# A change to a kernel

A Trainium2 kernel in raw Bass. Each change is traced through the code before it is run; then its result is given, and at the end why.

## The inputs

From the reference program:

~~~python
D_MODEL = 1024
BATCH = 1
SEQ = 512
DEPTH = 1
MEM_LEN = 256
HG_HEADS = 4
HG_KEY_DIM = 128
HG_VAL_DIM = 128
HG_KW = HG_HEADS * HG_KEY_DIM
HG_VW = HG_HEADS * HG_VAL_DIM
HG_CHUNK = 64
ATT_Q_HEADS = 8
ATT_KV_HEADS = 2
ATT_GROUP = ATT_Q_HEADS // ATT_KV_HEADS
ATT_HEAD_DIM = 64
ATT_QW = ATT_Q_HEADS * ATT_HEAD_DIM
ATT_KVW = ATT_KV_HEADS * ATT_HEAD_DIM
WINDOW = 128
ATT_BLOCK = 128
ROPE_THETA = 500000.0
ROT_DIM = ATT_HEAD_DIM // 4
MEM_HEADS = 4
MEM_HEAD_DIM = D_MODEL // MEM_HEADS
D_FF = 2816
CONV_WIDTH = 3
NORM_EPS = 1e-6
IN_SPLITS = (HG_KW, HG_KW, HG_KW, HG_VW, HG_VW, ATT_QW, ATT_KVW, ATT_KVW, D_MODEL, D_MODEL)
IN_COLS = sum(IN_SPLITS)
SPLIT_IDX = [int(c) for c in np.cumsum(IN_SPLITS)[:-1]]
CHUNK = 64
Q_BLOCK = 128
EPS = 1e-6
MLA_HEADS = 8
MLA_NOPE = 64
MLA_ROPE = 32
MLA_V = 64
MLA_Q_RANK = 384
MLA_KV_RANK = 256
ROPE_BASE = 10000.0
MLA_WIDTH = MLA_HEADS * MLA_V
DSA_HEADS = 8
DSA_HEAD_DIM = 64
DSA_WIDTH = DSA_HEADS * DSA_HEAD_DIM
def setup_inputs(seed=0):
    out = dict(first_inputs(seed))
    for name, value in second_inputs(seed + 1).items():
        if name != "x":
            out[name + "_2"] = value
    return out
def setup_inputs(seed=0):
    import zlib
    import numpy as np
    out = dict(_drawn_inputs(seed))
    spreads = {}
    factors = {'norm_mix': 4.625,
     'lower_bounds': 3.299,
     'hg_norm': 6.87,
     'attn_sink': 8.0,
     'norm_mem': 8.0,
     'norm_mem_kv': 8.0,
     'norm_ffn': 3.68,
     'conv_b': 8.0,
     'final_norm': 2.766,
     'norm_g_2': 4.432,
     'g_q_lat_2': 8.0,
     'g_kv_lat_2': 8.0}
    for name, (base, spread) in spreads.items():
        noise = np.random.default_rng([zlib.crc32(name.encode()), seed]).standard_normal(out[name].shape)
        drawn = base * np.exp(spread * noise) if base else spread * noise
        out[name] = __import__('jax').numpy.asarray(drawn.astype(out[name].dtype))
    for name, factor in factors.items():
        out[name] = (out[name] * factor).astype(out[name].dtype)
    return out
~~~

## The kernel

This version passes the check below. Parts that the changes do not touch are left out, as marked.

~~~python
from contextlib import ExitStack
import numpy as np
import concourse.bass as bass
from concourse import mybir
F32, F32R, I32 = mybir.dt.float32, mybir.dt.float32r, mybir.dt.int32
ACT = mybir.ActivationFunctionType
ALU = mybir.AluOpType
AX = mybir.AxisListType
P = 128
S = 512
ST = S // P
D = 1024
DC = D // P
# ... lines 14 to 33 left out
IDX_HEADS = 8
IDX_SCALE = 32 ** -0.5
IDXW_SCALE = IDX_HEADS ** -0.5
TOPK = 128
REL_BUCKETS = 32
REL_MAX = 128
TOEP = 640
BLK = 8
RAW = 4
SPL = 2
# ... lines 44 to 53 left out
STREAM = [
    ("head0", HEAD), ("head1", HEAD), ("head2", HEAD), ("head3", HEAD), ("q_a", [1] * 4),
    ("q_turn", [0] * 2), ("k_a", [1]), ("q_turn2", [0] * 2), ("g_first", [1]), ("v_a", [1, 0]),
    ("k_turn", [0]), ("g_rest", [1] * 3),
# ... lines 58 to 65 stand in the diff
FIRST, ENDS = {}, []
_slots = 0
for _name, _need in STREAM:
    FIRST[_name] = len(ENDS)
    for _k in _need:
        _slots += _k
        ENDS.append(_slots)
SLOTS = -(-_slots // RAW) * RAW
def running(table):
    at, n = {}, 0
    for name, count in table:
        at[name] = n
        n += count
    return at, n
def q_turn(c):
# ... lines 81 to 83 left out
SPLIT, _ = running([("mix", DC), ("rec", 4), ("att", 4), ("merged", DC), ("memory", DC), ("mem", DC),
                    ("mem_out", DC), ("ffn", DC), ("hidden", FC), ("mix2", DC), ("q_lat", 3),
                    ("c_kv", 2), ("y_a", 4), ("y_b", 4), ("merged2", DC)])
NORMS = ["mix", "memory", "mem", "ffn", "final", "mix2", "q_lat", "c_kv", "out"]
CHUNKS = {n: {"q_lat": 3, "c_kv": 2}.get(n, DC) for n in NORMS}
# ... lines 89 to 95 stand in the diff
ROTATE, _ = running([("first", 5), ("second", 3)])
def band(i):
    return max(0, i - 1), min(ST, i + 2)
def causal(i):
    return 0, i + 1
KINDS = {
    "window": dict(heads=[0, 4, 1, 5, 2, 6, 3, 7], keys=band, per_round=8, banks=1, out="att", group=2),
    "memory": dict(heads=list(range(MEM_HEADS)), keys=lambda i: (0, 2), per_round=4, banks=2, out="mem_out", group=1),
    "mla": dict(heads=list(range(8)), keys=causal, per_round=8, banks=1, out="y_a", group=2),
# ... lines 105 to 142 left out
NORM_LAG = 1
VEC, VEC_COLS = running([
    ("norm_mix", 8), ("norm_mem", 8), ("norm_mem_kv", 8), ("norm_ffn", 8), ("final_norm", 8),
    ("norm_g_2", 8), ("final_g_2", 8), ("g_q_lat_2", 3), ("g_kv_lat_2", 2), ("hg_norm", 4),
# ... lines 147 to 153 stand in the diff
def build(nc, stream, xT, memT, pos, vecs, ident_d, const_r, const_a, const_d, sink_d, relb_d, gvec, x1_d, outT):
    with ExitStack() as ctx:
        def sem(name):
            return ctx.enter_context(nc.semaphore(name))
        top = [1152]
        def aligned(size=512):
            step = 128 if size >= 512 else 32
            return -(-top[0] // step) * step
        def place(name, shape, dt=F32, at=None):
            size = 4 * int(np.prod(shape[1:]))
            off = aligned(size) if at is None else at
            assert off + size <= 229344, (name, off + size)
            if at is None:
                top[0] = off + size
            return nc.alloc_sbuf_tensor_at(name, shape, dt, offset=off)
        hT0 = top[0]
        hT = place("hT", [P, DC, S])
        nH = place("nH", [P, DC, S], F32R)
        nL = place("nL", [P, DC, S], F32R)
        ring = place("ring", [P, RAW, BLK * P])
        wH = place("wH", [P, SPL, BLK * P], F32R)
        wL = place("wL", [P, SPL, BLK * P], F32R)
        ident = place("ident", [P, P])
# ... lines 177 to 218 left out
        top[0] = gla0
# ... lines 220 to 233 left out
        top[0] = OVER
# ... lines 235 to 247 left out
        top[0] = OVER
# ... lines 249 to 259 left out
        top[0] = OVER
        cD = place("cD", [P, COLS_D])
        selm = place("selm", [P, 9 * P])
        wtok = place("wtok", [P, ST, IDX_HEADS])
# ... lines 264 to 271 stand in the diff
        dx = place("dx", [P, 4, S])
        dPT = place("dPT", [P, 2, ST, S])
        d0 = top[0]
        top[0] = late0
        qlat = place("qlat", [P, 3, S])
        ckv = place("ckv", [P, 2, S])
        qlH = place("qlH", [P, 3, S], F32R)
        qlL = place("qlL", [P, 3, S], F32R)
        ckH = place("ckH", [P, 2, S], F32R)
        ckL = place("ckL", [P, 2, S], F32R)
        qi = place("qi", [P, 2, S], at=d0 + 4 * (4 + 2 + 4 + 2 + 4 + 4 + 6) * S)
        assert top[0] <= d0
        top[0] = d0
        qn = place("qn", [P, 4, S])
        qp = place("qp", [P, 2, S])
        kn = place("kn", [P, 4, S])
        kpz = place("kpz", [P, 2, S])
        vA = place("vA", [P, ST, S])
        za = place("za", [P, 4, S])
# ... lines 291 to 297 stand in the diff
        vB = place("vB", [P, ST, S], at=hT0)
        zb = place("zb", [P, 4, S], at=hT0 + 16 * S)
        top[0] = d0
        toep = place("toep", [P, 4, S])
# ... lines 302 to 304 left out
        sgD = place("sgD", [P, 2, S], at=rl0)
# ... lines 306 to 309 left out
        pair = [ctx.enter_context(nc.psum_tensor(f"pair{i}", [P, 2 * S], F32)) for i in range(4)]
        def bank(b):
            return pair[b // 2][:, S * (b % 2):S * (b % 2) + S]
# ... lines 313 to 321 left out
        def c_d(name, a, b):
            return cD[:, AT_D[name] + a:AT_D[name] + b]
        landed = [sem(f"landed{i}") for i in range(RAW)]
        high_done = sem("high_done")
        split_done = sem("split_done")
        multiplied = sem("multiplied")
        freed = [sem("freed0"), sem("freed1")]
        phase = sem("phase")
        ld_vec, ld_a, ld_pos, ld_mem, ld_d, ld_toep, st_gvec, st_out = (
            sem(n) for n in ("ld_vec", "ld_a", "ld_pos", "ld_mem", "ld_d", "ld_toep", "st_gvec", "st_out"))
        ones_set, borders, angle_s, angle_c, tables, lb_diff, lb_exp = (
            sem(n) for n in ("ones_set", "borders", "angle_s", "angle_c", "tables", "lb_diff", "lb_exp"))
        ld_late = [sem(f"ld_late{h}") for h in range(4)]
        ld_x = [sem(f"ld_input{i}") for i in range(DC // 2)]
        half_done = sem("half_done")
        ld_r, st_x1, ld_x1 = sem("ld_r"), sem("st_x1"), sem("ld_x1")
        dve_own = sem("dve_own")
        sq_made, sq_added, sum_done, std_made, r_made = (
            sem(n) for n in ("sq_made", "sq_added", "sum_done", "std_made", "r_made"))
        v_turned = sem("v_turned")
        nt_made, nh_made, nl_made = sem("nt_made"), sem("nh_made"), sem("nl_made")
        sg_made = sem("sg_made")
        x1_made, y_made = sem("x1_made"), sem("y_made")
        rot_done, rot_used, rotated = sem("rot_done"), sem("rot_used"), sem("rotated")
# ... lines 346 to 352 stand in the diff
        conv_made, fsg_made = sem("conv_made"), sem("fsg_made")
        a_sc, a_max, a_neg, a_exp, a_prob, a_turn, a_pt, a_pv = (
            sem("a_" + n) for n in ("sc", "max", "neg", "exp", "prob", "turn", "pt", "pv"))
        t_sc, t_relu, t_acc = sem("t_sc"), sem("t_relu"), sem("t_acc")
        gv_done, gv_out = sem("gv_done"), sem("gv_out")
        gains_made, eps_set, uh_made, ul_made = (sem(n) for n in ("gains_made", "eps_set", "uh_made", "ul_made"))
        def out_of_bank(eng, g):
            eng.wait_ge(freed[g % 2], g // 2 + 1)
        block = ctx.enter_context(nc.Block())
        @block.sync
        def _(sp):
            for c in range(0, DC, 2):
                sp.dma_start(hT[:, c:c + 2, :], xT[:, c:c + 2, :]).then_inc(ld_x[c // 2], 16)
            slots = stream.rearrange("(n r) p m -> n r p m", r=RAW)
            for r in range(RAW):
                if r == 1:
                    sp.wait_ge(ld_x[-1], 16)
                sp.dma_start(ring[:, r, :], slots[0, r]).then_inc(landed[r], 16)
            with sp.Fori(0, SLOTS // RAW - 1) as n:
                for r in range(RAW):
                    sp.wait_ge(split_done, RAW * n + r + 1)
                    sp.dma_start(ring[:, r, :], slots[n + 1, r]).then_inc(landed[r], 16)
        @block.gpsimd
        def _(pool):
            pool.memset(ones[:, :], 1.0).then_inc(ones_set, 1)
            pool.memset(tick[:, :], 0.0).then_inc(ones_set, 1)
            pool.wait_ge(ones_set, 2)
            def split(r, turn_, n, used):
                pool.wait_ge(landed[r], 16 * turn_)
                if used is not None:
                    pool.wait_ge(multiplied, used)
                pool.tensor_tensor(tick[:, 1:2], tick[:, 0:1], tick[:, 0:1], ALU.add).then_inc(high_done, 1)
                pool.tensor_scalar(wH[:, r % SPL, :], ring[:, r, :], 1.0, 0.0, ALU.mult, ALU.add).then_inc(high_done, 1)
                pool.wait_ge(high_done, 2 * n)
                pool.tensor_tensor(wL[:, r % SPL, :], ring[:, r, :], wH[:, r % SPL, :].bitcast(F32),
                                   ALU.subtract).then_inc(split_done, 1)
            for r in range(RAW):
                split(r, 1, r + 1, r - SPL + 1 if r >= SPL else None)
            with pool.Fori(1, SLOTS // RAW) as n:
                for r in range(RAW):
                    split(r, n + 1, RAW * n + r + 1, RAW * n + r - SPL + 1)
        @block.tensor
        def _(pe):
            mm = nc.tensor.matmul
            n_slot, n_phase = [0], [0]
            def past_phase():
                n_phase[0] += 1
# ... lines 400 to 403 left out
            def norm_sum(name, width=S):
                pe.wait_ge(sq_added, ADDED[name] + CHUNKS[name] - 1)
                if NORMS.index(name):
                    pe.wait_ge(std_made, NORMS.index(name))
                mm(bank(7)[:, :width], ones[:, :], sums[:, :width], start=True, stop=True).then_inc(sum_done, 1)
            def open_slot():
                r = n_slot[0] % SPL
                n_slot[0] += 1
                pe.wait_ge(split_done, n_slot[0])
# ... lines 413 to 425 left out
            def project(stage, c0, n, xs, width=S, inputs=None):
                for c in range(c0, c0 + n):
                    out = open_bank(FIRST[stage] + c)[:, :width]
                    for k, x in enumerate(xs):
                        if k % BLK == 0:
                            r = open_slot()
                        if inputs == "unscaled" and c == c0:
                            pe.wait_ge(ul_made, k + 1)
                        elif inputs is not None and c == c0:
                            pe.wait_ge(nl_made, SPLIT[inputs] + k + 1)
                        last = three(out, weight(r, k % BLK), x, k == 0, k == len(xs) - 1)
                        if k % BLK == BLK - 1 or k == len(xs) - 1:
                            last.then_inc(multiplied, 1)
            def turn_chunk(stage, raw, at, k, tiles=ST):
                out_of_bank(pe, FIRST[stage] + raw)
                out = open_bank(FIRST[stage] + at)
                for t in range(tiles):
                    cs = slice(P * t, P * t + P)
                    last = nc.tensor.transpose(out[:, cs], vraw[:, k % 2, cs], ident[:, :])
                last.then_inc(v_turned, 1)
# ... lines 446 to 451 left out
            def halves(stage, first, n_slots, k_n, xs, then=None):
                for s in range(n_slots):
                    g = FIRST[stage] + first(s)
                    r = open_slot()
                    for half in range(2):
                        out = open_bank(g + half)
                        for k in range(k_n):
                            last = three(out, weight(r, k_n * half + k), xs[k], k == 0, k == k_n - 1)
                        if half == 0:
                            last.then_inc(half_done, 1)
# ... lines 462 to 468 stand in the diff
                    out = open_bank(at)
# ... lines 470 to 476 stand in the diff
                    project(f"head{h}", j, 1, n_parts, inputs="mix" if h + j == 0 else None)
                else:
                    turn_chunk(f"head{h}", 3, 4, TURNED[f"head{h}"])
# ... lines 480 to 489 left out
            def recurrence(beside):
# ... lines 491 to 493 left out
                def turn_logs(h):
# ... lines 495 to 497 left out
                    for d in range(2):
                        for i in range(ST):
                            cs = slice(P * i, P * i + P)
                            last = nc.tensor.transpose(bank(2 + d)[:, cs], lf[:, d, cs], ident[:, :])
                    last.then_inc(lf_turned, 1)
                def cross_decays(h):
# ... lines 504 to 506 left out
                    for i in range(ST):
                        cs = slice(P * i, P * i + P)
# ... lines 509 to 526 left out
                def tile_scores(h, i):
# ... lines 528 to 531 left out
                    for l in range(LEVELS):
                        cs = slice(P * l, P * l + P)
                        mm(pair[3][:, cs], X[:, n % 2, 1, cs], X[:, n % 2, 0, cs], start=True, stop=True)
                    cs = slice(P * i, P * i + P)
                    if i == 0:
                        pe.wait_ge(k_made, h + 1)
                    mm(pair[3][:, P * LEVELS:], kfb[:, cs], qT[:, h, cs], start=True, stop=True).then_inc(sc_done, 1)
                def cross_scores(h):
# ... lines 540 to 542 left out
                    for j in range(ST):
                        if h and j == ST - 1:
                            pe.wait_ge(o_out, h)
                        out, cs, t = bank(2 + (j + 1) % ST), slice(P * j, P * j + P), j ^ 1
# ... lines 547 to 604 left out
            def attention(name, terms, value, probs, turned, beside=lambda s: None, tail=lambda n: None):
                kind = KINDS[name]
                units, u0, n, group = kind["units"], kind["first"], len(kind["units"]), kind["group"]
# ... lines 608 to 633 left out
                def weigh(js):
# ... lines 635 to 639 left out
                    for bk in range(banks):
                        out = bank(6 + (rnd % 2 if banks == 1 else bk))
                        for n_t, (t, qs) in enumerate(kind["serves"]):
                            for j in js:
                                w, rows = value(kind["heads"][j], t, bk)
# ... lines 645 to 687 left out
            n_parts = parts(nH, nL, DC)
# ... lines 689 to 722 left out
            def window_terms(h, i, keys):
                rows = slice(64 * (h // 4), 64 * (h // 4) + 64)
                return [(qa[rows, h % 4, P * i:P * i + P], ka[rows, keys])]
            def window_value(h, t, bk):
                rows = slice(64 * (h // 4), 64 * (h // 4) + 64)
                return va[:, t, rows], rows
            def rec_beside(s):
                if s == 0:
                    pe.wait_ge(nl_made, SPLIT["rec"] + 4)
# ... lines 732 to 750 left out
            pe.wait_ge(nl_made, SPLIT["memory"] + DC)
# ... lines 752 to 777 left out
            norm_sum("final")
            mm(bank(6), ones[:, :], sums2[:, :], start=True, stop=False)
            mm(bank(6), eps[:, :], sums[:, :], start=False, stop=True).then_inc(sum_done, 1)
            project("q_lat", 1, 2, u_parts)
            project("c_kv", 0, 2, u_parts)
            pe.wait_ge(ld_d, 32)
            rows = slice(0, REL_BUCKETS)
# ... lines 785 to 814 stand in the diff
                if stage == "v_b":
                    values(stage, j)
                else:
                    project(stage, j, 1, n_parts)
            def dsa_beside(s):
                for (stage, j), a, b in dsa_pieces(s):
                    if stage == "v_b":
# ... lines 822 to 831 left out
            def mla_terms(h, i, keys):
                qs = slice(P * i, P * i + P)
                rows = head_rows(h)
# ... lines 835 to 854 left out
        def _(act):
            A = nc.scalar.activation
# ... lines 857 to 869 left out
            def copy_out(stage, c, dst, cols=None, scale=1.0):
                b, free = product(stage, c)
                A(dst, b if cols is None else cols(b), ACT.Copy, scale=scale).then_inc(free, 1)
            def squares(name, x, ready, width=S, chunks=None):
                for c in range(CHUNKS[name]) if chunks is None else chunks:
# ... lines 875 to 881 left out
                    A(sq[:, a % 2, :width] if c else sums[:, :width], x[:, c, :], ACT.Square).then_inc(sq_made, 1)
# ... lines 883 to 888 left out
            def norm(name, x, ready):
                squares(name, x, ready)
                deviation(name)
            def raw_out(stage, at, k, width=S):
                copy_out(stage, at, vraw[:, k % 2, :width], lambda b: b[:, :width])
            def turned_out(stage, at, k, dst, width=S, scale=1.0, few=P):
                act.wait_ge(v_turned, k + 1)
                copy_out(stage, at, dst, lambda b: b[:, :width].rearrange("p (t k) -> p t k", k=P)[:, :, :few], scale)
# ... lines 897 to 909 left out
            def sigmoids(stage, chunks):
                for c in chunks:
                    b, _ = product(stage, c)
                    y = SILU[stage] + c
                    if c >= 2:
                        out_of_bank(act, FIRST[stage] + c - 2)
                    A(sgb[:, y % 2, :], b, ACT.Sigmoid).then_inc(sg_made, 1)
# ... lines 917 to 1038 left out
            def mix_out(stage, k, sg, before=None):
                if k % 4 < 2:
                    c, ring = 2 * (k // 4) + k % 4, sg.shape[1]
# ... lines 1042 to 1136 left out
            for j in range(FC):
# ... lines 1138 to 1140 left out
                A(sgb[:, j % 2, :], cv[:, j % 2, :], ACT.Sigmoid).then_inc(fsg_made, 1)
# ... lines 1142 to 1145 left out
            for c in range(DC):
                out_of_bank(act, FIRST["down"] + c)
                A(uH[:, c, :], hT[:, c, :], ACT.Copy, scale=g12[:, c:c + 1]).then_inc(uh_made, 1)
                for n, total in ((0, sums), (1, sums2)):
# ... lines 1150 to 1155 left out
                    A(sq[:, a % 2, :] if c else total[:, :], hT[:, c, :], ACT.Square,
                      scale=vcol("final_norm", c) if n else 1.0).then_inc(sq_made, 1)
            act.dma_start(cD[:, :], const_d).then_inc(ld_d, 16)
            act.dma_start(relb[:, :], relb_d).then_inc(ld_d, 16)
            act.wait_ge(sum_done, NORMS.index("mix2") + 1)
            A(std[:, :], bank(6), ACT.Sqrt, scale=1.0 / D, bias=EPS * EPS).then_inc(std_made, 1)
            act.wait_ge(r_made, NORMS.index("final") + 1)
            A(std[:, :], bank(7), ACT.Sqrt, scale=1.0 / D, bias=EPS).then_inc(std_made, 1)
# ... lines 1164 to 1198 stand in the diff
                for c in range(2):
                    raw_out("ukv_v", 4 * s + c, TURNED["ukv_v"] + 2 * s + c)
                for c in range(2):
                    h = 2 * s + c
                    turned_out("ukv_v", 4 * s + 2 + c, TURNED["ukv_v"] + h, vA[:, :, P * h:P * h + P])
            barrier()
            act.wait_ge(st_x1, 16)
            act.dma_start(gvec, gv[:, None, :].broadcast_to([8, P, TOEP])).then_inc(st_gvec, 16)
# ... lines 1207 to 1219 left out
            def load_bias(h, done):
                act.dma_start(toep[:, h % 4, :], bass.AP(gvec.tensor, h * P * TOEP + P - 1, [[TOEP - 1, P], [1, S]])).then_inc(done, 16)
# ... lines 1222 to 1233 left out
            act.dma_start(hT[:, :, :], x1_d).then_inc(ld_x1, 16)
            merge("b_mix", sgD, mg2H, "merged2", "a_mix")
            norm("out", hT, residual("out2"))
            for c in range(DC):
                act.wait_ge(y_made, c + 1)
                act.dma_start(outT[:, c, :], hT[:, c, :]).then_inc(st_out, 16)
            act.wait_ge(st_out, 16 * DC)
        @block.vector
        def _(dve):
# ... lines 1243 to 1256 left out
            def open_split(name, c, width=S):
                k = SPLIT[name] + c
                if k >= 2:
                    dve.wait_ge(nl_made, k - 1)
                return nt[:, k % 2, :width]
            def low(name, c, hi, lo, width=S):
                k = SPLIT[name] + c
                dve.wait_ge(nh_made, k + 1)
                V.tensor_tensor(lo[:, c, :], nt[:, k % 2, :width], hi[:, c, :].bitcast(F32),
                                ALU.subtract).then_inc(nl_made, 1)
            def accumulate(name, c, width=S):
# ... lines 1268 to 1271 left out
                V.tensor_tensor(sums[:, :width], sums[:, :width], sq[:, a % 2, :width], ALU.add).then_inc(sq_added, 1)
            def accumulate_all(name, width=S):
                for c in range(1, CHUNKS[name]):
                    accumulate(name, c, width)
            def inverse(name, width=S):
                i = NORMS.index(name)
                dve.wait_ge(std_made, i + 1)
                V.reciprocal(rstd[:, :width], std[:, :width]).then_inc(r_made, 1)
                dve.wait_ge(r_made, i + 1)
# ... lines 1281 to 1283 left out
            def norm(name, x, gain, hi, lo, width=S, beside=lambda c: None):
                chunks = CHUNKS[name]
                for c in range(chunks):
                    beside(c)
                    normed(open_split(name, c, width), x, gain, c, width).then_inc(nt_made, 1)
                    if c:
                        low(name, c - 1, hi, lo, width)
                low(name, chunks - 1, hi, lo, width)
            def silu(stage, chunks, dst, scale=None):
                for c in chunks:
                    dve.wait_ge(sg_made, SILU[stage] + c + 1)
                    b, free = product(stage, c)
                    sg = sgb[:, (SILU[stage] + c) % 2, :]
                    if scale is None:
                        V.tensor_tensor(dst[:, c, :], b, sg, ALU.mult).then_inc(free, 1)
# ... lines 1299 to 1310 stand in the diff
                    out_of_bank(dve, at)
                V.tensor_tensor(x, x, sgb[:, m % 2, :], ALU.add).then_inc(rotated, 1)
            def residual(stage, name, chunks=range(DC), after=lambda c: None):
                for c in chunks:
                    b, free = product(stage, c)
                    V.tensor_tensor(hT[:, c, :], b, hT[:, c, :], ALU.add).then_inc(free, 1)
# ... lines 1317 to 1338 left out
            def recurrence():
# ... lines 1340 to 1344 left out
                def keys(h):
# ... lines 1346 to 1349 left out
                    V.tensor_tensor(kfb[:, :], kk[:, 0, h, :], kk[:, 1, h, :], ALU.add).then_inc(k_made, 1)
# ... lines 1351 to 1361 left out
                def tile(h, i):
                    n, m = UNITS * h + 1 + i, ST * h + i
                    dve.wait_ge(exp_done, n + 1)
                    if m >= 2:
                        dve.wait_ge(sc_done, m - 1)
                    cs = slice(P * i, P * i + P)
                    for l in range(LEVELS):
                        c = 1 << l
                        def two(x):
                            return x.rearrange("p (b two c) -> p two b c", two=2, c=c)
                        ls, xs = slice(HALF * l, HALF * l + HALF), slice(P * l, P * l + P)
                        for kind, half, b, src in ((0, 1, 0, qT[:, h, cs]), (0, 0, 1, qT[:, h, cs]),
                                                   (1, 0, 2, kk[:, 0, h, cs]), (1, 1, 3, kk[:, 1, h, cs])):
                            last = V.tensor_tensor(two(X[:, m % 2, kind, xs])[:, half],
                                                   E[:, n % 2, b, ls].rearrange("p (b c) -> p b c", c=c),
                                                   two(src)[:, half], ALU.mult)
                    last.then_inc(x_made, 1)
# ... lines 1379 to 1447 left out
            def rotary_angles():
# ... lines 1449 to 1452 left out
                for out, shift, lo, hi, done in ((sinA, 0.0, -pi, pi, angle_s),
# ... lines 1454 to 1457 left out
                    src = ang
# ... lines 1459 to 1526 left out
            def mix_pair(stage, p, sg, use):
                for c in (2 * p, 2 * p + 1):
# ... lines 1529 to 1534 left out
                    src, free = bank(g % 2), freed[g % 2]
# ... lines 1536 to 1619 left out
            for j in range(FC):
# ... lines 1621 to 1627 left out
                V.scalar_tensor_tensor(out=y, in0=x[:, 2:S + 2], scalar=w[2], in1=y,
                                       op0=ALU.mult, op1=ALU.add).then_inc(conv_made, 1)
# ... lines 1630 to 1641 left out
            def add_squares(c):
                for n, total in ((0, sums), (1, sums2)):
                    a = ADDED["final"] + 2 * (c - 1) + n
                    dve.wait_ge(sq_made, SQUARE["final"] + 2 * c + n + 1)
                    dve.wait_ge(sq_added, a)
                    V.tensor_tensor(total[:, :], total[:, :], sq[:, a % 2, :], ALU.add).then_inc(sq_added, 1)
            for c in range(DC):
# ... lines 1649 to 1651 left out
                V.tensor_tensor(hT[:, c, :], b, hT[:, c, :], ALU.add).then_inc(free, 1)
# ... lines 1653 to 1656 left out
            dve.wait_ge(std_made, NORMS.index("final") + 1)
            V.reciprocal(sums2[:, :], std[:, :]).then_inc(r_made, 1)
            dve.wait_ge(r_made, NORMS.index("final") + 1)
            def scaled(stage, c, dst):
                b, free = product(stage, c)
                V.tensor_tensor(dst[:, c, :], b, sums2[:, :], ALU.mult).then_inc(free, 1)
            scaled("q_lat", 0, qlat)
            for c in range(DC):
# ... lines 1665 to 1668 left out
                if c in (1, 4):
                    scaled("q_lat", 1 + c // 4, qlat)
            low("mix2", DC - 1, nH, nL)
            for c in range(2):
                scaled("c_kv", c, ckv)
            inverse("mix2")
            for c in range(DC):
# ... lines 1676 to 1726 stand in the diff
            def dsa_gate(stage, j):
                if stage == "z_b":
                    silu(stage, [j], zb)
            def mla_beside(s):
                for x in (2 * s, 2 * s + 1):
                    top_keys(2 + x // 16, x % 16)
# ... lines 1733 to 1754 left out
            for c in range(DC):
                normed(hT[:, c, :], hT, "final_g_2", c).then_inc(y_made, 1)
# ... lines 1757 to 1793 left out
def constants_d():
# ... lines 1795 to 1798 left out
    q, k = np.arange(P)[:, None], np.arange(S)[None, :] - (S - P)
    c["causal"] = np.where((k < 0) | (k // 64 <= q // 64), 0.0, NEG)
    rel = np.arange(TOEP) - (S - 1)
    nb, exact = REL_BUCKETS // 2, REL_BUCKETS // 4
    n = np.abs(rel)
    far = np.log(np.maximum(n, 1).astype(np.float32) / np.float32(exact)) / np.log(REL_MAX / exact) * (nb - exact)
    far = np.minimum(exact + far.astype(np.float32).astype(np.int32), nb - 1)
    bucket = (rel > 0) * nb + np.where(n < exact, n, far)
# ... lines 1807 to 1813 stand in the diff
    k, n = w.shape
    x = w.reshape(k // P, P, n // P, P).transpose(2, 1, 0, 3).reshape(n // P, P, k)
    if pad_to is not None:
        x = np.concatenate([x, np.zeros((n // P, P, pad_to - k), w.dtype)], 2)
    return x
def wide(w):
    return np.concatenate([w, np.zeros((w.shape[0], P - w.shape[1]), w.dtype)], 1)
def weight_stream(a):
# ... lines 1822 to 1840 left out
    q_lat, c_kv, k_rope, z_a, q_b, k_b, v_b, z_b, q_idx, k_idx, w_idx, gate_a2, gate_b2 = np.split(w2, cuts, 1)
    uq = a["w_uq_2"][0].reshape(384, 8, 96)
    uq = np.concatenate([uq[:, :, :64].reshape(384, 512), uq[:, [0, 2, 1, 3, 4, 6, 5, 7], 64:].reshape(384, 256)], 1)
    ukv = a["w_ukv_2"][0].reshape(256, 8, 128)
    ukv_k, ukv_v = ukv[:, :, :64].reshape(256, 512), ukv[:, :, 64:].reshape(256, 512)
    parts = {
        "g_first": blocks(g_r[:, :P]), "g_rest": blocks(g_r[:, P:]),
        "q_a": blocks(q_a), "k_a": blocks(k_a), "v_a": blocks(v_a),
        "rec_mix": mixed(gate_r, a["w_br_rec"][0]), "att_mix": mixed(gate_a, br_att),
        "mix_out": blocks(a["w_mix_out"][0]),
# ... lines 1851 to 1858 stand in the diff
    }
    for h in range(HG_HEADS):
        cs = slice(P * h, P * h + P)
        parts[f"head{h}"] = np.concatenate([blocks(w[:, cs]) for w in (fz_f, fz_b, q_r, i_r)], 0)
    for h in range(MEM_HEADS):
        cs = slice(256 * h, 256 * h + 256)
        parts[f"mem{h}"] = np.concatenate([blocks(w[:, cs]) for w in (mem_k, mem_v, a["w_mem_q"][0])], 0)
# ... lines 1866 to 1882 left out
    return np.concatenate([named[n] for n in VEC], 1)
# ... lines 1884 to 1886 left out
def kernel(**inputs):
# ... lines 1888 to 1901 left out
    x1_d = nc.dram_tensor("x1_d", (P, DC, S), F32).ap()
# ... lines 1903 to 1907 left out
~~~

## The check

Each version is built for the chip and then run in the instruction-level simulator with its race detector on. The run must end, and the outputs must be finite and agree with the reference within bounds. A version can fail by a data race, a semaphore race, a deadlock, NaN or inf, wrong values, a read of memory that it has not written, or a refusal by the build. The simulator fills memory that was never written with NaN and refuses most reads of bytes that still belong to an earlier tile. The race detector takes semaphore waits and drains, with what follows from them, as order. Queue order serves between TensorE's matmuls and transposes, except in the row-tile case below; on another engine it does not order a compute instruction's write after an earlier compute instruction's read, whatever the distance. It also counts as data races, when nothing orders them, two engines on one PSUM bank and 32-partition quadrant, reads included; two matmuls from different row tiles of one tiling mode into one bank and quadrant; and two Pool instructions in which different Q7 cores both read or both write the same 16 partitions, the cores being counted from each operand's start partition. A wait on an engine's compute instruction covers its earlier compute instructions. Most reads of SBUF or PSUM bytes last written under another tensor's name are refused, padding included.

## Change 1, to the kernel above

~~~diff
--- before.py
+++ after.py
@@ -58,8 +58,8 @@
     ("rec_mix", MIX), ("att_mix", MIX), ("mix_out", [1] * DC),
     ("mem0", MEM_HEAD), ("mem1", MEM_HEAD), ("mem2", MEM_HEAD), ("mem3", MEM_HEAD), ("mem_o", [1] * DC),
     ("up", [1] * (2 * FC)), ("down", [3] * DC),
-    ("q_lat", [1] * 3), ("c_kv", [1] * 2), ("q_idx", [1] * 2), ("w_idx", [1]), ("k_idx", [1]), ("w_turn", [0]),
-    ("k_rope", [1]), ("z_a", [1] * 4), ("uq", [1, 0] * 3), ("ukv_k", [1, 0] * 2), ("ukv_v", [1, 0, 0, 0] * 2),
+    ("q_lat", [1] * 3), ("c_kv", [1] * 2), ("q_idx", [1] * 2), ("small", [1]),
+    ("z_a", [1] * 4), ("uq", [1, 0] * 3), ("ukv_k", [1, 0] * 2), ("ukv_v", [1, 0, 0, 0] * 2),
     ("q_b", [1] * 4), ("k_b", [1] * 4), ("v_b", VALUES), ("z_b", [1] * 4),
     ("a_mix", MIX), ("b_mix", MIX), ("out2", [1] * DC),
 ]
@@ -89,7 +89,7 @@
 SQUARE, _ = running([(n, CHUNKS[n]) for n in NORMS])
 ADDED, _ = running([(n, CHUNKS[n] - 1) for n in NORMS])
 TURNED, _ = running([(f"head{h}", 1) for h in range(HG_HEADS)] + [("v_a", 1)] + [(f"mem{h}", 2) for h in range(MEM_HEADS)]
-                    + [("w_idx", 1), ("ukv_v", 4), ("v_b", 4)])
+                    + [("ukv_v", 4), ("v_b", 4)])
 SILU, _ = running([("q_r", 4), ("g_r", 4), ("z_a", 4), ("z_b", 4)])
 HALF_DONE, _ = running([("rec_mix", DC // 2), ("att_mix", DC // 2), ("uq", 3), ("ukv_k", 2), ("ukv_v", 2),
                         ("a_mix", DC // 2), ("b_mix", DC // 2)])
@@ -147,7 +147,8 @@
     ("conv_w", 3 * FC), ("conv_b", FC), ("lower", 16), ("inv_freq", 1)])
 CONST_R = [("Qf", LQ), ("Qb", LQ), ("Kf", LQ), ("Kb", LQ), ("Pf", P), ("Uf", P), ("Pb", P), ("Ub", P), ("all", P)]
 CONST_A = [("level", 8 * P), ("perm", P), ("band", 3 * P)]
-CONST_D = [("perm", P), ("cos", S), ("sin", S), ("causal", S), ("onehot", TOEP), ("group", 4), ("parity", 2)]
+CONST_D = [("perm", P), ("cos", S), ("sin", S), ("causal", S), ("onehot", TOEP), ("rep_k", P), ("rep_r", P), ("rep_p", P),
+           ("parity", 2)]
 AT_R, COLS_R = running(CONST_R)
 AT_A, COLS_A = running(CONST_A)
 AT_D, COLS_D = running(CONST_D)
@@ -264,8 +265,8 @@
         gv = place("gv", [8, TOEP])
         relb = place("relb", [REL_BUCKETS, 8])
         best = place("best", [P, 8])
-        rl0 = aligned()
-        rl = place("rl", [P, 2, S])
+        rl0 = top[0] = aligned()
+        top[0] += 4 * 2 * S
         late0 = top[0] = aligned()
         yaH = place("yaH", [P, 4, S], F32R)
         yaL = place("yaL", [P, 4, S], F32R)
@@ -291,7 +292,8 @@
         b0 = top[0]
         kp = place("kp", [P, S])
         ki = place("ki", [P, S])
-        kiz = place("kiz", [P, 4, S])
+        rl = place("rl", [P, 2, 2, S])
+        pk = place("pk", [P, S], at=rl0)
         top[0] = b0
         qb = place("qb", [P, 4, S])
         kb = place("kb", [P, 4, S])
@@ -346,7 +348,7 @@
         f_made, lf_made, lf_turned, lh_made, lft_made, zero_one = (
             sem(n) for n in ("f_made", "lf_made", "lf_turned", "lh_made", "lft_made", "zero_one"))
         dec_done, exp_done, x_made, k_made = (sem(n) for n in ("dec_done", "exp_done", "x_made", "k_made"))
-        kiz_made, kpz_made = sem("kiz_made"), sem("kpz_made")
+        rep_done, rep_out, kpz_made = sem("rep_done"), sem("rep_out"), sem("kpz_made")
         sc_done, masked, s_made = sem("sc_done"), sem("masked"), sem("s_made")
         cross_done, cross_out, o_done, o_out = (sem(n) for n in ("cross_done", "cross_out", "o_done", "o_out"))
         o_sq, o_sum, o_std, o_norm = (sem(n) for n in ("o_sq", "o_sum", "o_std", "o_norm"))
@@ -462,7 +464,7 @@
                     last.then_inc(multiplied, 1)
                     if then is not None:
                         then(s)
-            def rotate(name, n, src, raw, perm, at=None):
+            def rotate(name, n, src, raw, perm, at=None, to=None):
                 m = ROTATE[name] + n
                 out_of_bank(pe, raw)
                 if at is not None:
@@ -470,7 +472,7 @@
                 else:
                     if n >= 2:
                         pe.wait_ge(rot_used, n - 1)
-                    out = bank(4 + m % 2)
+                    out = bank(4 + m % 2 if to is None else to)
                 mm(out, perm, src, start=True, stop=True).then_inc(rot_done, 1)
             def head_step(h, j):
                 if j < 4:
@@ -785,30 +787,43 @@
             mm(bank(4)[0:8, :], relb[:, :], c_d("onehot", 0, S)[rows, :], start=True, stop=True)
             mm(bank(5)[0:8, :TOEP - S], relb[:, :], c_d("onehot", S, TOEP)[rows, :], start=True, stop=True).then_inc(gv_done, 1)
             project("q_idx", 0, 2, n_parts, inputs="mix2")
-            project("w_idx", 0, 1, n_parts)
-            project("k_idx", 0, 1, n_parts)
-            turn_chunk("w_idx", 0, FIRST["w_turn"] - FIRST["w_idx"], TURNED["w_idx"])
-            project("k_rope", 0, 1, n_parts)
+            project("small", 0, 1, n_parts)
             project("z_a", 0, 1, n_parts)
+            out_of_bank(pe, FIRST["small"])
+            pe.wait_ge(gv_out, 2)
+            pe.wait_ge(std_made, NORMS.index("final") + 1)
+            for i in range(ST):
+                cs = slice(P * i, P * i + P)
+                last = nc.tensor.transpose(bank(4)[:, cs], pk[:, cs], ident[:, :])
+            last.then_inc(rep_done, 1)
+            mm(bank(2), c_d("rep_k", 0, P), pk[:, :], start=True, stop=True).then_inc(rep_done, 1)
+            mm(bank(3), c_d("rep_r", 0, P), pk[:, :], start=True, stop=True).then_inc(rep_done, 1)
+            rotate("second", 0, pk[:, :], FIRST["small"], c_d("rep_p", 0, P), to=6)
+            def index_scores(n):
+                i, h4 = n // 2 + 1, n % 2
+                w = P * (i + 1)
+                if n:
+                    pe.wait_ge(t_relu, 2 * n)
+                else:
+                    pe.wait_ge(rep_out, 3)
+                for g in range(4):
+                    rows = slice(32 * g, 32 * g + 32)
+                    last = mm(bank(2 + g)[:, :w], qi[rows, h4, P * i:P * i + P], ki[rows, :w], start=True, stop=True)
+                last.then_inc(t_sc, 1)
             norm_sum("q_lat")
             project("z_a", 1, 1, n_parts)
+            index_scores(0)
             norm_sum("c_kv")
-            pe.wait_ge(kiz_made, 4)
             project("z_a", 2, 1, n_parts)
-            for n in range(3 * IDX_HEADS):
-                i, h = n // IDX_HEADS + 1, n % IDX_HEADS
-                if n == 2:
-                    project("z_a", 3, 1, n_parts)
-                if n >= 2:
-                    pe.wait_ge(t_relu, n - 1)
-                mm(bank(2 + n % 2)[:, :P * (i + 1)], qi[:, h // 4, P * i:P * i + P], kiz[:, h % 4, :P * (i + 1)],
-                   start=True, stop=True).then_inc(t_sc, 1)
-            pe.wait_ge(t_relu, 3 * IDX_HEADS)
-            rotate("second", 0, kp[:, :], FIRST["k_rope"], c_d("perm", 0, P))
+            index_scores(1)
+            project("z_a", 3, 1, n_parts)
+            index_scores(2)
             ql, ck = parts(qlH, qlL, 3), parts(ckH, ckL, 2)
+            pe.wait_ge(nl_made, SPLIT["q_lat"] + 3)
+            halves("uq", lambda s: 2 * s, 3, 3, ql, lambda s: index_scores(3 + s))
             pe.wait_ge(nl_made, SPLIT["c_kv"] + 2)
-            halves("uq", lambda s: 2 * s, 3, 3, ql)
             halves("ukv_k", lambda s: 2 * s, 2, 2, ck)
+            pe.wait_ge(t_relu, 12)
             for c in range(2):
                 rotate("second", 1 + c, qp[:, c, :], FIRST["uq"] + 4 + c, c_d("perm", 0, P))
             def dsa_product(stage, j):
@@ -1164,35 +1179,44 @@
             highs("mix2", nH, DC)
             for c in range(2):
                 copy_out("q_idx", c, qi[:, c, :])
-            raw_out("w_idx", 0, TURNED["w_idx"])
-            copy_out("k_idx", 0, ki[:, :])
-            turned_out("w_turn", 0, TURNED["w_idx"], wtok[:, :, :], scale=IDXW_SCALE, few=IDX_HEADS)
-            act.wait_ge(x1_made, DC)
-            act.dma_start(x1_d, hT[:, :, :]).then_inc(st_x1, 16)
             act.wait_ge(gv_done, 1)
             A(gv[:, :S], bank(4)[0:8, :], ACT.Copy).then_inc(gv_out, 1)
             A(gv[:, S:], bank(5)[0:8, :TOEP - S], ACT.Copy).then_inc(gv_out, 1)
             act.wait_ge(gv_out, 2)
             squares("q_lat", qlat, lambda c: out_of_bank(act, FIRST["q_lat"] + c))
-            copy_out("k_rope", 0, kp[:, :])
+            copy_out("small", 0, pk[:, :])
             sigmoids("z_a", [0])
+            act.wait_ge(rep_done, 1)
+            A(wtok[:, :, :], bank(4).rearrange("p (t k) -> p t k", k=P)[:, :, 64:64 + IDX_HEADS], ACT.Copy,
+              scale=IDXW_SCALE).then_inc(rep_out, 1)
+            for n, (b, dst) in enumerate(((2, ki), (3, kp))):
+                act.wait_ge(rep_done, 2 + n)
+                A(dst[:, :], bank(b), ACT.Copy).then_inc(rep_out, 1)
+            def index_relu(n):
+                w = P * (n // 2 + 2)
+                act.wait_ge(t_sc, n + 1)
+                for m in (2 * n, 2 * n + 1):
+                    if m >= 2:
+                        act.wait_ge(t_acc, 2 * (m - 1))
+                    A(rl[:, m % 2, :, :w], pair[1 + m % 2][:, :].rearrange("p (b t) -> p b t", b=2)[:, :, :w],
+                      ACT.Relu, scale=IDX_SCALE).then_inc(t_relu, 1)
             deviation("q_lat")
+            sigmoids("z_a", [1])
             squares("c_kv", ckv, lambda c: out_of_bank(act, FIRST["c_kv"] + c))
+            index_relu(0)
             highs("q_lat", qlH, 3)
-            sigmoids("z_a", [1])
+            act.wait_ge(x1_made, DC)
+            act.dma_start(x1_d, hT[:, :, :]).then_inc(st_x1, 16)
             deviation("c_kv")
+            sigmoids("z_a", [2])
+            index_relu(1)
             highs("c_kv", ckH, 2)
-            sigmoids("z_a", [2])
-            for n in range(3 * IDX_HEADS):
-                if n == 2:
-                    sigmoids("z_a", [3])
-                w = P * (n // IDX_HEADS + 2)
-                act.wait_ge(t_sc, n + 1)
-                if n >= 2:
-                    act.wait_ge(t_acc, n - 1)
-                A(rl[:, n % 2, :w], bank(2 + n % 2)[:, :w], ACT.Relu, scale=IDX_SCALE).then_inc(t_relu, 1)
-            for c in range(6):
-                copy_out("uq", c, qn[:, c, :] if c < 4 else qp[:, c - 4, :])
+            sigmoids("z_a", [3])
+            index_relu(2)
+            for s in range(3):
+                for c in (2 * s, 2 * s + 1):
+                    copy_out("uq", c, qn[:, c, :] if c < 4 else qp[:, c - 4, :])
+                index_relu(3 + s)
             for c in range(4):
                 copy_out("ukv_k", c, kn[:, c, :])
             for s in range(2):
@@ -1299,12 +1323,12 @@
                     else:
                         V.scalar_tensor_tensor(out=dst[:, c, :], in0=b, scalar=scale, in1=sg,
                                                op0=ALU.mult, op1=ALU.mult).then_inc(free, 1)
-            def rotate(name, n, x, cos, sin, at=None):
+            def rotate(name, n, x, cos, sin, at=None, to=None):
                 m = ROTATE[name] + n
                 dve.wait_ge(rot_done, m + 1)
                 if m:
                     dve.wait_ge(rotated, m)
-                partners, read = (bank(4 + m % 2), rot_used) if at is None else (bank(at % 2), freed[at % 2])
+                partners, read = (bank(4 + m % 2 if to is None else to), rot_used) if at is None else (bank(at % 2), freed[at % 2])
                 V.tensor_tensor(sgb[:, m % 2, :], partners, sin, ALU.mult).then_inc(read, 1)
                 own(V.tensor_tensor(x, x, cos, ALU.mult))
                 if at is not None:
@@ -1676,51 +1700,56 @@
                 V.scalar_tensor_tensor(out=hT[:, c, :], in0=hT[:, c, :], scalar=vcol("final_norm", c), in1=rstd[:, :],
                                        op0=ALU.mult, op1=ALU.mult).then_inc(x1_made, 1)
             dve.wait_ge(ld_d, 32)
-            out_of_bank(dve, FIRST["k_idx"])
-            for g in range(4):
-                V.tensor_scalar(kiz[:, g, :], ki[:, :], c_d("group", g, g + 1), None, ALU.mult).then_inc(kiz_made, 1)
             accumulate_all("q_lat")
             silu("z_a", [0], za)
             inverse("q_lat")
-            accumulate_all("c_kv")
             norm("q_lat", qlat, "g_q_lat_2", qlH, qlL)
             silu("z_a", [1], za)
-            inverse("c_kv")
-            norm("c_kv", ckv, "g_kv_lat_2", ckH, ckL)
-            out_of_bank(dve, FIRST["w_turn"])
+            accumulate_all("c_kv")
             at = {1: 0, 2: 2 * P, 3: 5 * P}
-            silu("z_a", [2], za)
-            for n in range(3 * IDX_HEADS):
-                if n == 2:
-                    silu("z_a", [3], za)
-                i, h = n // IDX_HEADS + 1, n % IDX_HEADS
-                w = P * (i + 1)
-                acc = selm[:, at[i]:at[i] + w]
-                dve.wait_ge(t_relu, n + 1)
-                if h:
-                    dve.wait_ge(t_acc, n)
-                V.scalar_tensor_tensor(out=acc, in0=rl[:, n % 2, :w], scalar=wtok[:, i, h:h + 1],
-                                       in1=acc if h else c_d("causal", S - w, S),
-                                       op0=ALU.mult, op1=ALU.add).then_inc(t_acc, 1)
-            dve.wait_ge(t_acc, 3 * IDX_HEADS)
             def top_keys(i, rnd):
                 acc = selm[:, at[i]:at[i] + P * (i + 1)]
                 own(V.max(best[:, :], acc))
                 own(V.match_replace(acc, best[:, :], acc, TAKEN))
                 if rnd == TOPK // 8 - 1:
                     own(V.tensor_scalar(acc, acc, 0.9 * TAKEN, NEG, ALU.is_gt, ALU.mult))
+            def index_sum(n):
+                i, h4 = n // 2 + 1, n % 2
+                w = P * (i + 1)
+                acc = selm[:, at[i]:at[i] + w]
+                for k in range(4):
+                    h, done = 4 * h4 + k, 4 * n + k
+                    dve.wait_ge(t_relu, 2 * n + k // 2 + 1)
+                    if h:
+                        dve.wait_ge(t_acc, done)
+                    V.scalar_tensor_tensor(out=acc, in0=rl[:, k // 2, k % 2, :w], scalar=wtok[:, i, h:h + 1],
+                                           in1=acc if h else c_d("causal", S - w, S),
+                                           op0=ALU.mult, op1=ALU.add).then_inc(t_acc, 1)
+            dve.wait_ge(rep_out, 1)
+            index_sum(0)
+            inverse("c_kv")
+            silu("z_a", [2], za)
+            index_sum(1)
+            norm("c_kv", ckv, "g_kv_lat_2", ckH, ckL)
+            silu("z_a", [3], za)
+            index_sum(2)
+            dve.wait_ge(t_acc, 8)
+            for n in (3, 4, 5):
+                for r in range(3 * n - 9, 3 * n - 6):
+                    top_keys(1, r)
+                index_sum(n)
             for c in (2, 3):
                 out_of_bank(dve, FIRST["z_a"] + c)
-            rotate("second", 0, kp[:, :], c_d("cos", 0, S), c_d("sin", 0, S))
+            dve.wait_ge(rep_out, 3)
+            rotate("second", 0, kp[:, :], c_d("cos", 0, S), c_d("sin", 0, S), to=6)
             dve.wait_ge(rotated, ROTATE["second"] + 1)
             for g in range(2):
                 V.tensor_scalar(kpz[:, g, :], kp[:, :], c_d("parity", g, g + 1), None, ALU.mult).then_inc(kpz_made, 1)
-            for r in range(TOPK // 8 // 2):
-                top_keys(1, r)
             for c in range(2):
                 rotate("second", 1 + c, qp[:, c, :], c_d("cos", 0, S), c_d("sin", 0, S))
-            for r in range(TOPK // 8 // 2, TOPK // 8):
+            for r in range(9, TOPK // 8):
                 top_keys(1, r)
+            dve.wait_ge(t_acc, 3 * IDX_HEADS)
             barrier()
             def causal_mask(i):
                 return c_d("causal", S - P * (i + 1), S)
@@ -1807,7 +1836,9 @@
     onehot = np.zeros((P, TOEP), np.float32)
     onehot[bucket, np.arange(TOEP)] = 1.0
     c["onehot"] = onehot
-    c["group"] = np.arange(P)[:, None] // 32 == np.arange(4)[None, :]
+    c["rep_k"] = np.arange(P)[:, None] == np.arange(P)[None, :] % 32
+    c["rep_r"] = np.arange(P)[:, None] == 32 + np.arange(P)[None, :] % 32
+    c["rep_p"] = np.roll(c["perm"] * (np.arange(P)[:, None] < 32), 32, 0)[:, np.arange(P) % 32]
     c["parity"] = np.arange(P)[:, None] // 32 % 2 == np.arange(2)[None, :]
     return np.concatenate([np.asarray(c[n], np.float32) for n, _ in CONST_D], 1)
 def blocks(w, pad_to=None):
@@ -1851,8 +1882,8 @@
         "mem_o": blocks(a["w_mem_o"][0]),
         "up": np.stack([gate, up], 1).reshape(-1, P, SLOT),
         "down": blocks(a["w_down"][0], 3 * SLOT).reshape(DC, P, 3, SLOT).transpose(0, 2, 1, 3).reshape(-1, P, SLOT),
-        "q_idx": blocks(q_idx), "k_idx": blocks(np.tile(k_idx, (1, 4))), "w_idx": blocks(wide(w_idx)),
-        "q_lat": blocks(q_lat), "c_kv": blocks(c_kv), "k_rope": blocks(np.tile(k_rope, (1, 4))),
+        "q_idx": blocks(q_idx), "small": blocks(wide(np.concatenate([k_idx, k_rope, w_idx], 1))),
+        "q_lat": blocks(q_lat), "c_kv": blocks(c_kv),
         "uq": per_slot(blocks(uq), 2), "ukv_k": per_slot(blocks(ukv_k), 2), "ukv_v": per_slot(blocks(ukv_v), 2),
         "z_a": blocks(z_a), "q_b": blocks(q_b), "k_b": blocks(k_b), "v_b": blocks(v_b), "z_b": blocks(z_b),
         "a_mix": mixed(gate_a2, a["w_o_a_2"][0]), "b_mix": mixed(gate_b2, a["w_o_b_2"][0]), "out2": blocks(a["w_out_2"][0]),
~~~

### Trace

1. The hunks in order.
   - STREAM: `w_idx`, `k_idx`, `w_turn` and `k_rope` go; one `small` slot comes. FIRST, ENDS, `_slots` and bank parities shift.
   - TURNED loses `w_idx`.
   - CONST_D: `group` goes; `rep_k`, `rep_r` and `rep_p` come.
   - Placement: `rl` becomes [P,2,2,S] where `kiz` was; `pk` lies at `rl0`.
   - Semaphores: `rep_done`, `rep_out` replace `kiz_made`.
   - `rotate` on PE and DVE takes `to`, used with bank 6.
   - PE: transposes and replications into banks 2 to 4, `index_scores` into banks 2 to 5, some inside `halves`.
   - ACT: `index_relu`, with the x1 store later. DVE: `index_sum`, with `top_keys` interleaved.
   - Host: new constants and the packed `small` weights.

2. Host values. `small` holds k_idx in columns 0..31, k_rope in 32..63 and w_idx in 64..71, padded to 128. `rep_k` picks row m%32 and `rep_r` row 32+m%32. `rep_p` moves the first 32 rows of perm to rows 32..63 and repeats its columns, which equals perm on the tiled key when perm repeats per 32. `wtok` reads transposed columns 64..71. These agree with the old layout.

3. Placement. From d0, in units of S floats, qn to za take 4+2+4+2+4+4=20; kp and ki bring it to 22, rl to 26, and `qi` stands at 26. No overlap. The cD growth is 3·128−4=380 columns, 1520 bytes per partition; the total cannot be formed from the printed lines. `pk` keeps to the first 2048 of the 4096 bytes still reserved at rl0.

4. Banks 2 to 6. Could the new matmuls meet a reader? Bank 4 held the gv product, and `pe.wait_ge(gv_out, 2)` covers ACT's reads of banks 4 and 5. Bank 6 held the sum read by the fifth `std_made`, and PE waits for `NORMS.index("final") + 1` = 5. `index_scores(0)` waits `rep_out` 3, so ACT has read banks 4, 2 and 3. The later rotations into banks 4 and 5 follow `t_relu` 12, and six units of two give 12. Closed.

5. Row tiles. In `index_scores`, group g reads rows 32g..32g+31 and writes bank 2+g, so no bank receives two row tiles of that mode. The Trainium skill allows tile starts at 0/32/64/96 and says matmuls complete in program order, so the one `t_sc` on the last is enough.

6. Index ring. Unit n makes relus m=2n and 2n+1; m=2 waits `t_acc` 2, which is heads 0 and 1 of unit 0; m=11 waits 20, the heads through m=9. `index_sum` waits `t_relu` 2n+1 for k=0,1 and 2n+2 for k=2,3; the last `done` is 23 and the final count 24. `top_keys(1, …)` begins after `t_acc` 8, when both units of i=1 are added. Its rounds are 0–2, 3–5, 6–8, then 9–15: all sixteen.

7. Engine order. `index_relu(0)` stands before `highs("q_lat")`, while DVE may sit in `norm("q_lat")` waiting for `nh_made`. Does that cycle? `index_relu(0)` needs only PE's first scores and no `t_acc`; those need `rep_out` 3, already given, and `z_a` 1, whose bank is freed by the copy of `small`. ACT moves on. Unit 3 scores need `t_relu` 6 after `uq` slot 0, whose banks are freed by `silu("z_a", [2])` and `[3]`; DVE reaches both without unit 3. No cycle here.

8. The rotation of kp. DVE waits `rep_out` 3 before writing kp, PE reads pk instead, and m=5 writes sgb slot 1 after `out_of_bank` for z_a 2 and 3. Closed.

9. The stream total. `SLOTS = -(-_slots // RAW) * RAW` with RAW=4, and gpsimd splits every one of the SLOTS slots, padding included. Do its waits still end? The four head stages have 4 slots each (the four concatenated 128-column blocks): 16. q_a, k_a, g_first, v_a and g_rest give 4+1+1+1+3=10, making 26. The omitted MIX occurs four times in total, so it contributes a multiple of 4 whatever its value; the same holds for MEM_HEAD. With 12 per MIX (8 gate blocks, and 8 half-width blocks packed in pairs) and 6 per memory head, the first two mixes and mix_out give 58, the memory heads and mem_o 90, up 44 gives 134, down 24 gives 158.

10. Continuing: q_lat 3, c_kv 2, q_idx 2, small 1 reach 166; z_a 4, uq 3, ukv_k 2, ukv_v 2 reach 177; q_b, k_b, v_b, z_b at four each reach 193 (v_b is 512 columns, four blocks); two mixes and out2 reach 225. The old stream had three slots in place of `small`, so 227. Both round to SLOTS=228: the padding was one slot and is now three.

11. The gpsimd loop: `split(r, n + 1, RAW * n + r + 1, RAW * n + r - SPL + 1)`, with `pool.wait_ge(multiplied, used)`. Its first trip, n=1 and r=0, asks for 3. The last trip has n=56: r=0 asks for 223, r=1 for 224, r=2 for 225, r=3 for 226.

12. Who increments `multiplied`? Once per opened slot on PE: in the printed code, `project` at each end of a block of 8 or the last k, and `halves` after its second half. Padding slots belong to no stage, so the printed PE code opens none. The old count 227 exceeded 226 by one, so the passing code needed no extra increment. The new count ends at 225, and the wait for 226 at slot index 227 cannot be met.

13. Could the omitted names upset this count? HEAD, MIX and MEM_HEAD each enter four times and vanish modulo 4; VALUES and FC rest on the weight shapes: v_b's four blocks fix VALUES at four, and D_FF = 2816 fixes `up` at 44. Hence `_slots` is 1 modulo 4 and padding is three, whatever the exact total. The left-out PE lines could contain a draining increment, but nothing printed calls for one.

14. Weighing. The bank, ring and data checks close; the space total stays open. Independent of schedule, Pool's final split waits for a slot that PE never multiplies, so the Block cannot finish, even though the output stores may complete. The forecast is a hang.

Verdict before the run: it deadlocks (chance of passing: 4 in 100).

### Result

The version deadlocked.

~~~text
DeadlockException: Deadlock detected!
simulate(): machine quiescent with 7 timeline(s) still parked — deadlock:
  The program has branches, so an instruction said to be still to come may never run.
  Core 0: PL is stuck at I-293 (TensorTensor, kernel.py:386): multiplied (Sem106) is 225 and must be >= 226. Everything found on this core that adds to it has run; PE I-7785 (Matmult, kernel.py:423) is the last in program order.
  Core 0: PE is stuck at I-12808 (EventSemaphore, just after kernel.py:410): barrier_Pool_Activation_PE_DVE_SP_release (Sem97) is 0 and must be >= 1. PL I-12815 (EventSemaphore) would add 4, but comes 9 instructions after I-293, where PL is stuck.
  Core 0: SP is stuck at I-12812 (EventSemaphore): barrier_Pool_Activation_PE_DVE_SP_release (Sem97) is 0 and must be >= 1. PL I-12815 (EventSemaphore) would add 4, but comes 9 instructions after I-293, where PL is stuck.
  Core 0: DVE is stuck at I-12810 (EventSemaphore, just after kernel.py:1306): barrier_Pool_Activation_PE_DVE_SP_release (Sem97) is 0 and must be >= 1. PL I-12815 (EventSemaphore) would add 4, but comes 9 instructions after I-293, where PL is stuck.
  Core 0: ACT is stuck at I-12806 (EventSemaphore, just after kernel.py:1263): barrier_Pool_Activation_PE_DVE_SP_release (Sem97) is 0 and must be >= 1. PL I-12815 (EventSemaphore) would add 4, but comes 9 instructions after I-293, where PL is stuck.
~~~

## Trying a fix

Steps 11 and 12 found this fault. PL stands at I-293 with `multiplied` at 225 and 226 required, the wait of slot index 227. PE, ACT, DVE and SP wait only for the closing barrier. A repair must cap Pool's padding waits at `_slots`, the last count PE can give.

~~~diff
--- before.py
+++ after.py
@@ -391,7 +391,10 @@
             for r in range(RAW):
                 split(r, 1, r + 1, r - SPL + 1 if r >= SPL else None)
-            with pool.Fori(1, SLOTS // RAW) as n:
+            with pool.Fori(1, SLOTS // RAW - 1) as n:
                 for r in range(RAW):
                     split(r, n + 1, RAW * n + r + 1, RAW * n + r - SPL + 1)
+            for r in range(RAW):
+                g = SLOTS - RAW + r
+                split(r, SLOTS // RAW, g + 1, min(g - SPL + 1, _slots))
         @block.tensor
         def _(pe):
~~~

The peeled turn waits for 223, 224, 225 and 225, all of which PE reaches. Slot 227 reuses half 1, which PE last read for slot 223; Pool's own use for slot 225 is covered by the `high_done` wait of slot 226. Every ring load is still awaited. The remaining risk is a wrong value in the new index schedule that the hang hid, since the left-out lines cannot be checked. Chance of passing: 77 in 100.

The patched version passed the check.

The run confirms that capping the last turn's waits at `_slots` lets the block finish, and that the index schedule holds in the simulator; the patched version was not run on a chip. The patch cures the fault. Its cap gives up no ordering that PE's reads need, and it keeps the whole change, but `sp` still loads three padding slots and Pool still splits them. The cap is not the only repair, as the text before the run has it: skipping the padding slots in both the Pool and `sp` loops would be another.

## Why change 1 failed

A wait for at least a count needs increments that add up to that count to exist. PE gives one per opened slot, and the last padded slot asks for `SLOTS` − 2, so `RAW` = 4 and `SPL` = 2 tolerate at most two padding slots. Before the change there was one. The rule comes from the code's arithmetic, and the run bears it out. A chip would hang too: the Trainium skill's page on debugging hangs names unsatisfiable semaphore waits as a cause.

The trace in hindsight. The verdict before the run was right, and steps 9 to 13 decided it. Recounted, 58, 90, 134, 158, 166, 177, 193 and 225 all hold. Step 9 inferred 12 per MIX, whose packing is left out, and 6 per memory head, which the printed `parts[f"mem{h}"]` line gives; the final count bears out the total, and the argument modulo 4 did not need them. Step 13's doubt about a draining increment is settled: everything found that adds to `multiplied` had run. Step 3's open space total is settled by the build having produced a program. The patched version keeps the bank, ring and row-tile code of steps 4 to 8, and the check accepts it.

To carry over. When a change alters the number of streamed slots in a loop rounded up to a multiple, recount the padding and compare the last padded slot's wait with the final count of the semaphore. Here one padding slot was within the slack of SPL = 2, and three were not.
